# Far-home schedule for the expert value stream, and later loading of the MLA key and value weights

A Trainium2 kernel in raw Bass, reviewed for correctness before it was run.

## The reference

~~~python
import math
import jax, jax.numpy as jnp
from jax import lax
import numpy as np
D_MODEL = 1024
BATCH = 1
SEQ = 256
DEPTH = 2
CHUNK = 64
N_MIXERS = 2
N_CONV_LAYERS = (DEPTH + 1) // 2
N_MLA_LAYERS = DEPTH // 2
CONV_WIDTH = 31
MLA_HEADS = 8
MLA_NOPE = 128
MLA_ROPE = 64
MLA_V = 128
MLA_Q_RANK = 384
MLA_KV_RANK = 256
ROPE_THETA = 10000.0
Q_BLOCK = 128
PEER_HEADS = 8
PEER_N_KEYS = 128
PEER_N_EXPERTS = PEER_N_KEYS * PEER_N_KEYS
PEER_D_QUERY = 256
PEER_TOPK = 16
PEER_TOKEN_BLOCK = 128
LN_EPS = 1e-5
RMS_EPS = 1e-6
DEEPNORM_ALPHA = (2 * DEPTH) ** 0.25
DEEPNORM_BETA = (8 * DEPTH) ** -0.25
kernel_name = 'hybrid_conv_mla_peer_deepnorm'
def layer_norm(x, g, b):
    xf = x.astype(jnp.float32)
    mu = jnp.mean(xf, axis=-1, keepdims=True)
    var = jnp.mean(jnp.square(xf - mu), axis=-1, keepdims=True)
    y = (xf - mu) * lax.rsqrt(var + LN_EPS)
    return (y * g.astype(jnp.float32) + b.astype(jnp.float32)).astype(x.dtype)
def rms_norm(x, g):
    xf = x.astype(jnp.float32)
    y = xf * lax.rsqrt(jnp.mean(jnp.square(xf), axis=-1, keepdims=True) + RMS_EPS)
    return (y * g.astype(jnp.float32)).astype(x.dtype)
def rope_tables(positions):
    inv = 1.0 / (ROPE_THETA ** (jnp.arange(0, MLA_ROPE, 2, dtype=jnp.float32) / MLA_ROPE))
    ang = positions.astype(jnp.float32)[..., None] * inv
    return jnp.cos(ang), jnp.sin(ang)
def rotary(t, cos, sin):
    half = t.shape[-1] // 2
    t1, t2 = t[..., :half], t[..., half:]
    cos = cos.astype(t.dtype)
    sin = sin.astype(t.dtype)
    return jnp.concatenate([t1 * cos - t2 * sin, t2 * cos + t1 * sin], axis=-1)
def conv_module(x, w_in, b_in, w_dw, b_dw, ln_g, ln_b, w_out, b_out):
    h = x @ w_in + b_in
    a, gate = jnp.split(h, 2, axis=-1)
    h = a * jax.nn.sigmoid(gate)
    h = lax.conv_general_dilated(
        h, w_dw[:, None, :], window_strides=(1,), padding=[(CONV_WIDTH - 1, 0)],
        dimension_numbers=('NWC', 'WIO', 'NWC'), feature_group_count=D_MODEL) + b_dw
    h = jax.nn.silu(layer_norm(h, ln_g, ln_b))
    return h @ w_out + b_out
def mla_mixer(x, cos, sin, w_in, q_norm, kv_norm, w_uq, w_uk, w_uv, w_out):
    B, S, _ = x.shape
    c = x @ w_in
    c_q = rms_norm(c[..., :MLA_Q_RANK], q_norm)
    c_kv = rms_norm(c[..., MLA_Q_RANK:MLA_Q_RANK + MLA_KV_RANK], kv_norm)
    k_rope = rotary(c[..., MLA_Q_RANK + MLA_KV_RANK:], cos, sin)
    q = (c_q @ w_uq).reshape(B, S, MLA_HEADS, MLA_NOPE + MLA_ROPE)
    q_nope = q[..., :MLA_NOPE]
    q_rope = rotary(q[..., MLA_NOPE:], cos[:, :, None, :], sin[:, :, None, :])
    k_nope = (c_kv @ w_uk).reshape(B, S, MLA_HEADS, MLA_NOPE)
    v = (c_kv @ w_uv).reshape(B, S, MLA_HEADS, MLA_V)
    scale = (MLA_NOPE + MLA_ROPE) ** -0.5
    nb = S // Q_BLOCK
    key_chunk = jnp.arange(S) // CHUNK
    def to_blocks(t):
        return t.reshape(B, nb, Q_BLOCK, *t.shape[2:]).swapaxes(0, 1)
    def attend(args):
        qn, qr, start = args
        s = (jnp.einsum('bqhd,bkhd->bhqk', qn, k_nope)
             + jnp.einsum('bqhr,bkr->bhqk', qr, k_rope)).astype(jnp.float32) * scale
        q_chunk = (start + jnp.arange(Q_BLOCK)) // CHUNK
        mask = key_chunk[None, :] <= q_chunk[:, None]
        s = jnp.where(mask, s, jnp.finfo(jnp.float32).min)
        p = jax.nn.softmax(s, axis=-1).astype(v.dtype)
        return jnp.einsum('bhqk,bkhd->bqhd', p, v)
    starts = jnp.arange(nb, dtype=jnp.int32) * Q_BLOCK
    o = lax.map(attend, (to_blocks(q_nope), to_blocks(q_rope), starts))
    o = o.swapaxes(0, 1).reshape(B, S, MLA_HEADS * MLA_V)
    return o @ w_out
def peer(x, w_q, sub_keys, u, v):
    B, S, D = x.shape
    T = B * S
    xt = x.reshape(T, D)
    q = (xt @ w_q).reshape(T, PEER_HEADS, 2, PEER_D_QUERY // 2)
    s = jnp.einsum('thpd,pnd->thpn', q, sub_keys).astype(jnp.float32)
    sv, si = lax.top_k(s, PEER_TOPK)
    cand = sv[:, :, 0, :, None] + sv[:, :, 1, None, :]
    cv, ci = lax.top_k(cand.reshape(T, PEER_HEADS, PEER_TOPK * PEER_TOPK), PEER_TOPK)
    i1 = jnp.take_along_axis(si[:, :, 0, :], ci // PEER_TOPK, axis=-1)
    i2 = jnp.take_along_axis(si[:, :, 1, :], ci % PEER_TOPK, axis=-1)
    experts = (i1 * PEER_N_KEYS + i2).reshape(T, PEER_HEADS * PEER_TOPK)
    gates = jax.nn.softmax(cv, axis=-1).reshape(T, PEER_HEADS * PEER_TOPK).astype(x.dtype)
    nb = T // PEER_TOKEN_BLOCK
    def expert_block(args):
        xb, eb, gb = args
        ub = jnp.take(u, eb, axis=0)
        a = jax.nn.gelu(jnp.einsum('td,tkd->tk', xb, ub), approximate=False) * gb
        vb = jnp.take(v, eb, axis=0)
        return jnp.einsum('tk,tkd->td', a, vb)
    y = lax.map(expert_block, (xt.reshape(nb, PEER_TOKEN_BLOCK, D),
                               experts.reshape(nb, PEER_TOKEN_BLOCK, -1),
                               gates.reshape(nb, PEER_TOKEN_BLOCK, -1)))
    return y.reshape(B, S, D)
def setup_inputs(seed: int = 0) -> dict:
    key = jax.random.key(seed)
    ks = jax.random.split(key, 32)
    f32 = jnp.float32
    D, L, Lc, Lm = D_MODEL, DEPTH, N_CONV_LAYERS, N_MLA_LAYERS
    nrm = lambda k, shape, s: jax.random.normal(k, shape, f32) * s
    gain = lambda k, shape: 1.0 + 0.02 * jax.random.normal(k, shape, f32)
    x = jax.random.normal(ks[0], (BATCH, SEQ, D), f32)
    offsets = jax.random.randint(ks[1], (BATCH, 1), 0, 4096, dtype=jnp.int32)
    positions = offsets + jnp.arange(SEQ, dtype=jnp.int32)[None, :]
    return {
        'x': x,
        'positions': positions,
        'conv_w_in': nrm(ks[2], (Lc, D, 2 * D), D ** -0.5),
        'conv_b_in': nrm(ks[3], (Lc, 2 * D), 0.02),
        'conv_w_dw': nrm(ks[4], (Lc, CONV_WIDTH, D), CONV_WIDTH ** -0.5),
        'conv_b_dw': nrm(ks[5], (Lc, D), 0.02),
        'conv_ln_g': gain(ks[6], (Lc, D)),
        'conv_ln_b': nrm(ks[7], (Lc, D), 0.02),
        'conv_w_out': nrm(ks[8], (Lc, D, D), D ** -0.5 * DEEPNORM_BETA),
        'conv_b_out': nrm(ks[9], (Lc, D), 0.02),
        'mla_w_in': nrm(ks[10], (Lm, D, MLA_Q_RANK + MLA_KV_RANK + MLA_ROPE), D ** -0.5),
        'mla_q_norm': gain(ks[11], (Lm, MLA_Q_RANK)),
        'mla_kv_norm': gain(ks[12], (Lm, MLA_KV_RANK)),
        'mla_w_uq': nrm(ks[13], (Lm, MLA_Q_RANK, MLA_HEADS * (MLA_NOPE + MLA_ROPE)), MLA_Q_RANK ** -0.5),
        'mla_w_uk': nrm(ks[14], (Lm, MLA_KV_RANK, MLA_HEADS * MLA_NOPE), MLA_KV_RANK ** -0.5),
        'mla_w_uv': nrm(ks[15], (Lm, MLA_KV_RANK, MLA_HEADS * MLA_V), MLA_KV_RANK ** -0.5 * DEEPNORM_BETA),
        'mla_w_out': nrm(ks[16], (Lm, MLA_HEADS * MLA_V, D), (MLA_HEADS * MLA_V) ** -0.5 * DEEPNORM_BETA),
        'peer_w_q': nrm(ks[17], (L, D, PEER_HEADS * PEER_D_QUERY), D ** -0.5),
        'peer_sub_keys': nrm(ks[18], (L, 2, PEER_N_KEYS, PEER_D_QUERY // 2), (PEER_D_QUERY // 2) ** -0.5),
        'peer_u': nrm(ks[19], (L, PEER_N_EXPERTS, D), D ** -0.5),
        'peer_v': nrm(ks[20], (L, PEER_N_EXPERTS, D), DEEPNORM_BETA),
        'ln1_g': gain(ks[21], (L, D)),
        'ln1_b': nrm(ks[22], (L, D), 0.02),
        'ln2_g': gain(ks[23], (L, D)),
        'ln2_b': nrm(ks[24], (L, D), 0.02),
    }
def reference(x, positions, conv_w_in, conv_b_in, conv_w_dw, conv_b_dw, conv_ln_g, conv_ln_b,
              conv_w_out, conv_b_out, mla_w_in, mla_q_norm, mla_kv_norm, mla_w_uq, mla_w_uk,
              mla_w_uv, mla_w_out, peer_w_q, peer_sub_keys, peer_u, peer_v,
              ln1_g, ln1_b, ln2_g, ln2_b):
    cos, sin = rope_tables(positions)
    for i in range(DEPTH):
        j = i // N_MIXERS
        if i % N_MIXERS == 0:
            mix = conv_module(x, conv_w_in[j], conv_b_in[j], conv_w_dw[j], conv_b_dw[j],
                              conv_ln_g[j], conv_ln_b[j], conv_w_out[j], conv_b_out[j])
        else:
            mix = mla_mixer(x, cos, sin, mla_w_in[j], mla_q_norm[j], mla_kv_norm[j],
                            mla_w_uq[j], mla_w_uk[j], mla_w_uv[j], mla_w_out[j])
        x = layer_norm(DEEPNORM_ALPHA * x + mix, ln1_g[i], ln1_b[i])
        ff = peer(x, peer_w_q[i], peer_sub_keys[i], peer_u[i], peer_v[i])
        x = layer_norm(DEEPNORM_ALPHA * x + ff, ln2_g[i], ln2_b[i])
    return x
_drawn_inputs = setup_inputs
def setup_inputs(seed=0):
    import zlib
    import numpy as np
    out = dict(_drawn_inputs(seed))
    spreads = {}
    factors = {'mla_q_norm': 8.0, 'mla_kv_norm': 8.0}
    for name, (base, spread) in spreads.items():
        noise = np.random.default_rng([zlib.crc32(name.encode()), seed]).standard_normal(out[name].shape)
        drawn = base * np.exp(spread * noise) if base else spread * noise
        out[name] = __import__('jax').numpy.asarray(drawn.astype(out[name].dtype))
    for name, factor in factors.items():
        out[name] = (out[name] * factor).astype(out[name].dtype)
    return out
~~~

## The kernel before

This version passed the check below.

Parts that the change does not touch are left out, as marked.

~~~python
from contextlib import ExitStack
import concourse.bass as bass
from concourse import mybir
F32 = mybir.dt.float32
F32R = mybir.dt.float32r
F16 = mybir.dt.float16
I32 = mybir.dt.int32
U32 = mybir.dt.uint32
ACT = mybir.ActivationFunctionType
ALU = mybir.AluOpType
AX = mybir.AxisListType
P = 128
D = 1024
T = 256
HALVES = T // P
KD = D // P
DEPTH = 2
ALPHA = float((2 * DEPTH) ** 0.25)
LN_EPS = 1e-5
RMS_EPS = 1e-6
TAPS = 31
PAD = TAPS - 1
ROW = PAD + T + 2
PE_CHUNKS = (5, 6)
POOL_CHUNK = 7
DIAG_LOADS = 4
DIAG_AT = (3, 5, 7, 9, 11, 13)
ROWS_AT, COPY_AT = 20, 20
LANES = ((0, 1), (2, 3))
SHARED, SHARED_TAPS = 4, 22
AHEAD = 12
GLU_AT = {28: 2, 42: 3, 56: 4, 70: 5, 84: 6, 98: 7}
PRODUCTS = 6
GROUPS = 4
PER_GROUP = KD // GROUPS
HEADS = 8
NOPE, ROPE = 128, 64
Q_RANK, KV_RANK = 384, 256
KQ, KKV = Q_RANK // P, KV_RANK // P
CHUNK = 64
SCALE = float((NOPE + ROPE) ** -0.5)
MASKED = -1e30
PH = 8
NKEYS = 128
TOPK = 16
HP = 2 * PH
LOWEST = -3.0e38
RING = 3
BANKS = 4
EARLY = 40
EXP_AT = 27
PICK_LOWS = (25, 31)
TALL, WIDE = 4, 4
CANDS = TALL * TOPK + (TOPK - TALL) * WIDE
BATCH = 8
BATCHES = T // BATCH
PER_BATCH = 2
GATE_SCALE = 2.0 ** 15
assert EARLY + PER_BATCH * BATCHES <= NKEYS
OUT_HIGHS = (0, 1, 2, 3, 4, 5, 7, 8)
OUT_LAG, OUT_WHOLE, OUT_TURN = 2, 2, 3
ANGLES_AT = (16, 24, 32, 40)
TRIG_AT = 56
WEIGHTS_AT = (94, 98, 102, 106, 110, 114)
STREAM = [("conv_in", 2 * KD), ("conv_out", KD), ("wq0", HP), ("u0", NKEYS), ("v0", NKEYS),
          ("mla_in", KQ + KKV + 1), ("mla_out", KD), ("wq1", HP), ("u1", NKEYS), ("v1", NKEYS)]
FIRST, BLOCKS = {}, {}
_g = 0
for _name, _n in STREAM:
    FIRST[_name], BLOCKS[_name] = _g, _n
    _g += _n
LEAD = {"wq0": 4, "mla_in": KQ + KKV + 1, "wq1": 4}
LEAD_COLS = 512
PROJECTED = {"wq0": KD}
PROJECTED["u0"] = PROJECTED["wq0"] + HP - LEAD["wq0"]
PROJECTED["wq1"] = PROJECTED["u0"] + NKEYS
PROJECTED["u1"] = PROJECTED["wq1"] + HP - LEAD["wq1"]
PARTS = 2
PART = KD // PARTS
X_PARTS = 4
X_PART = KD // X_PARTS
SPLITS_BEFORE = [X_PARTS + HALVES * GROUPS + HALVES * PARTS * _n for _n in range(2 * DEPTH - 1)]
C_BIN, C_BDW, C_LNG, C_LNB, C_TAPS = 0, 2 * KD, 3 * KD, 4 * KD, 5 * KD
CONV_COLS = 5 * KD + KD * TAPS
M_FREQ = KQ + KKV
MLA_COLS = KQ + KKV + 1
LN_ROWS = [3, 2, 2, 2]
TAIL = 8
TURN_AFTER = 2
GROW_FROM, GROW_EVERY = 72, 9
FAR = {}
def far(name, n, slot):
    FAR[FIRST[name] + n] = slot
for _n, _room in enumerate((91, 99, 107, 44, 52)):
    far("conv_out", RING + _n, _room)
for _n, _room in enumerate((64, 75, 83, 0)):
    far("wq0", _n, _room)
V_FAR = (32, 40, 48, 56, 64, 0, 8, 16, 24)
for _layer in range(DEPTH):
    for _i in range(GROW_FROM, NKEYS + (LEAD["mla_in"] if _layer == 0 else 0)):
        _k = (_i - GROW_FROM) % (len(V_FAR) + RING)
        if _k < len(V_FAR):
            far(f"v{_layer}", _i, V_FAR[_k])
for _n, _room in enumerate((74, 82, 90, 12, 100)):
    far("mla_out", RING + _n, _room)
for _n, _room in enumerate((112, 120, 0, 20)):
    far("wq1", _n, _room)
OUT_LOWS_POOL = [FIRST["conv_out"] + _n for _n in (1, 2, 3, 4, 5, 7)]
USED_BEFORE = {}
_last = {}
for _c in range(_g):
    _home = ("far", FAR[_c]) if _c in FAR else _c % RING
    if _home in _last and (_c not in FAR or _last[_home] >= _c - 2 * (len(V_FAR) + RING)):
        USED_BEFORE[_c] = _last[_home] + 1
    _last[_home] = _c
def last_high(c):
    n = c - FIRST["v0"] if c < FIRST["mla_in"] else c - FIRST["v1"]
    return c + RING + max(0, n - GROW_FROM + 1) // GROW_EVERY
def bank_of(n):
    return (n + RING) % BANKS
def gated_tokens(n):
    return min(T, BATCH * ((n - EARLY) // PER_BATCH + 1))
def program(nc, x_rows, x_cols, positions, conv_par, diag, mla_par, ln_par, keys, w_uq, w_uk, w_uv,
            blocks, out):
    with ExitStack() as ctx:
        def sb(name, shape, dtype=F32):
            return ctx.enter_context(nc.sbuf_tensor(name, shape, dtype))
        def sem(name):
            return ctx.enter_context(nc.semaphore(name))
        big_at = -(-nc.sbuf_base // 32) * 32
        big = sb("big", [P, NKEYS, T])
        far_homes = nc.alloc_sbuf_tensor_at("far_homes", [P, NKEYS, T], F32R, offset=big_at)
        raw = sb("raw", [P, RING, D])
        high = sb("high", [P, RING, D], F32R)
        low = sb("low", [P, RING, D], F32R)
        xT_high = sb("xT_high", [P, KD, T], F32R)
        xT_low = sb("xT_low", [P, KD, T], F32R)
        x = sb("x", [P, HALVES, D])
        aux = sb("aux", [P, 3 * D])
        iota = sb("iota", [P, P])
        ident = sb("ident", [P, P])
        ones = sb("ones", [P, P])
        index2 = sb("index2", [P, BATCHES, 2, BATCH, 2], F16)
        gate2 = sb("gate2", [P, BATCHES, 2, BATCH, 2], F16)
        iota16 = sb("iota16", [P, P], F16)
        warm = sb("warm", [P, 4])
        stats = sb("stats", [P, 64])
        mla_p = sb("mla_p", [P, MLA_COLS])
        work = ctx.enter_context(nc.psum_tensor("work", [P, 4, 512], F32))
        y = ctx.enter_context(nc.psum_tensor("y", [P, 4, 512], F32))
        def room(slot, width, dtype=None):
            flat = big[:].rearrange("p b t -> p (b t)")[:, slot * T:slot * T + width]
            return flat if dtype is None else flat.bitcast(dtype)
        xT_in = room(0, KD * T).rearrange("p (k t) -> p k t", k=KD)
        conv_p = room(8, CONV_COLS)
# ... lines 156 to 159 left out
        row_stats = room(10, 64)
        diagonals = room(60, len(PE_CHUNKS) * TAPS * P).rearrange("p (c m) -> p c m", m=TAPS * P)
        products = room(0, PRODUCTS * T).rearrange("p (s t) -> p s t", t=T)
        pool_sums = room(40, 2 * T).rearrange("p (s t) -> p s t", s=2)
# ... lines 164 to 205 left out
        att_st = room(72, 64)
        uq_w = room(74, 12 * KQ * P).rearrange("p (j k c) -> p j k c", k=KQ, c=P)
        uk_w = room(92, HEADS * KKV * P).rearrange("p (j k c) -> p j k c", k=KKV, c=P)
        uv_w = room(100, KKV * D).rearrange("p (k n) -> p k n", n=D)
        k_masked = room(108, 2 * T).rearrange("p (q t) -> p q t", q=2)
        landed = [sem(f"block_landed_{s}") for s in range(RING)]
# ... lines 212 to 218 left out
        first_low = sem("first_half_block_low")
        diag_in = [sem(f"diagonals_in_{c}") for c in range(len(PE_CHUNKS))]
        conv_par_in = sem("conv_parameters_in")
        keys_in = sem("keys_in")
        x_in = sem("x_in")
        ln_in = [sem(f"ln_rows_in_{n}") for n in range(2 * DEPTH)]
        w_uq_in = sem("query_weights_in")
        w_ukv_in = sem("key_and_value_weights_in")
        mla_par_in = sem("mla_parameters_in")
        consts = sem("constants_made")
        pool_fill = sem("pool_fill")
        a_high = sem("a_high_made")
        a_low = sem("a_low_made")
        x_ready = [sem("x_half_0_normalised"),
                   sem("x_half_1_normalised")]
# ... lines 234 to 411 left out
        def _(pe):
            def wait_low(c):
                pe.wait_ge(low_made[c % RING], c // RING + 1)
            def project_block(name, c, splits=None, release=False):
# ... lines 416 to 418 left out
                if name[0] == "u":
                    out_ = work[:, bank_of(c - first), 0:T]
                    if c >= first + BANKS:
                        pe.wait_ge(emptied, c - BANKS + 1 - first + PROJECTED[name])
                elif name == "conv_in":
                    out_ = work[:, c % BANKS, 0:T]
                    if c >= BANKS:
                        chunk, gate = divmod(c - BANKS, 2)
                        pe.wait_ge(emptied if gate else glu_ok, chunk + 1)
                else:
                    out_ = work[:, c % RING, 0:T]
                    full = first + LEAD.get(name, 0)
# ... lines 431 to 433 left out
                for k in range(KD):
                    if splits is not None and k % X_PART == 0:
                        wait_xT(splits + k // X_PART)
                        if k == 0:
                            pe.wait_ge(first_low, 1)
                        elif k == PART:
                            wait_low(c)
                    cols = slice(k * P, (k + 1) * P)
                    for n, (w, m) in enumerate(((w_high, xT_high), (w_high, xT_low), (w_low, xT_high))):
                        mm = nc.tensor.matmul(out_, w[:, cols], m[:, k, :],
                                              start=(k == 0 and n == 0),
                                              stop=(k == KD - 1 and n == 2))
                    if release and k == RING - 1:
                        mm.then_inc(xT_free, 1)
                mm.then_inc(block_used, 1)
            def project(name, lo=0, hi=None, splits=None):
                first = FIRST[name]
                for c in range(first + lo, first + (hi or BLOCKS[name])):
                    project_block(name, c, splits if c == first else None)
            def lead(name, norm, h, blocks, width, out_):
                rows = slice(h * P, (h + 1) * P)
                for m in blocks:
                    c = FIRST[name] + m
# ... lines 457 to 459 left out
                    for n_in in range(D // width):
                        k = (m - blocks[0]) * (D // width) + n_in
                        if k % PART == 0:
                            wait_xT(SPLITS_BEFORE[norm] + PARTS * h + k // PART + 1)
                        cols = slice(n_in * width, (n_in + 1) * width)
                        for n, (a, w) in enumerate(((xT_high, w_high), (xT_high, w_low), (xT_low, w_high))):
                            mm = nc.tensor.matmul(out_, a[:, k, rows], w[:, cols],
                                                  start=(k == 0 and n == 0),
                                                  stop=(k == KD - 1 and n == 2))
                    if h == HALVES - 1:
                        mm.then_inc(block_used, 1)
                return mm
            def turn_rows(dst, src, n):
                for j in range(n):
                    cols = slice(j * P, (j + 1) * P)
                    mm = nc.tensor.transpose(dst[:, cols], src[:, cols], ident[:])
                return mm
            def combine_block(a_slot, c, start, stop, halves=range(HALVES), sides=range(2)):
                w_high, w_low = high_at(c), low_at(c)
                for h in halves:
                    rows = slice(h * P, (h + 1) * P)
                    for n, (a, v) in enumerate(((xT_high, w_high), (xT_high, w_low), (xT_low, w_high))):
                        for m in sides:
                            mm = nc.tensor.matmul(y[:, 2 * h + m, :], a[:, a_slot, rows],
                                                  v[:, m * 512:(m + 1) * 512],
                                                  start=(start and n == 0), stop=(stop and n == 2))
                if HALVES - 1 in halves and 1 in sides:
                    mm.then_inc(block_used, 1)
                return mm
            def combine_second_half(part, norm, blocks, turn_after, wait_block=None):
                for n in blocks:
                    if wait_block is not None:
                        wait_block(n)
                    mm = part(n, (1,), (0,))
                mm.then_inc(y_left, 1)
                for i, n in enumerate(blocks):
                    if i == turn_after and norm < 2 * DEPTH - 1:
                        turn_half(norm, 0)
                    part(n, (1,), (1,))
            def combine_tail(first, norm, wait_block, whole, wait_half=None):
                def part(n, halves, sides=range(2)):
                    return combine_block(n, first + n, whole and n == 0, n == TAIL - 1, halves, sides)
                for n in range(TAIL):
                    wait_block(first + n)
# ... lines 504 to 506 left out
            def turn_half(n, h):
                for k in range(KD):
                    if h == 0 and k == 0:
                        pe.wait_ge(x_ready[0], n + 1)
                    elif h == 1 and k % PART == 0:
                        pe.wait_ge(x_ready[1], PARTS * n + k // PART + 1)
                    mm = nc.tensor.transpose(work[:, 2 * h + k // 4, (k % 4) * P:(k % 4 + 1) * P],
# ... lines 514 to 532 left out
            for c, k in enumerate(PE_CHUNKS):
                pe.wait_ge(glu_ok, k + 1)
                pe.wait_ge(diag_in[c], 16 * DIAG_LOADS)
                for w in range(TAPS):
                    mm = nc.tensor.matmul(y[:, c, 0:T], diagonals[:, c, w * P:(w + 1) * P],
                                          padded[:, k, w:w + T], start=(w == 0), stop=(w == TAPS - 1))
                    if c == 1 and w == ROWS_AT:
                        pe.wait_ge(emptied, KD)
                        pe.wait_ge(glu_ok, KD)
# ... lines 542 to 555 left out
                n = c - FIRST["conv_out"]
                wait_low(c)
                if n % PER_GROUP == 0:
                    wait_xT(X_PARTS + n // PER_GROUP + 1)
                if n in (2, 4):
                    to_columns(1, n // 2 - 1)
            def wait_conv_half(n):
                if n % PER_GROUP == 0:
                    wait_xT(X_PARTS + GROUPS + n // PER_GROUP + 1)
            to_columns(0, 0)
            to_columns(0, 1)
            combine_tail(FIRST["conv_out"], 0, wait_conv, True, wait_conv_half)
            for layer in range(DEPTH):
                if layer == 1:
                    latents, keys_ = range(0, 4), range(4, LEAD["mla_in"])
                    lead("mla_in", 1, 0, latents, LEAD_COLS, y[:, 0, :]).then_inc(lead_mm, 1)
                    turn_half(1, 1)
                    lead("mla_in", 1, 1, latents, LEAD_COLS, y[:, 2, :])
                    lead("mla_in", 1, 0, keys_, KV_RANK, y[:, 1, 0:KV_RANK]).then_inc(lead_mm, 1)
                    pe.wait_ge(q_rows_ok, 1)
                    turn_rows(work[:, 0, :], lat_rows[:, 0, 0:LEAD_COLS], 4).then_inc(lat_turned, 1)
                    lead("mla_in", 1, 1, keys_, KV_RANK, y[:, 3, 0:KV_RANK])
                    pe.wait_ge(q_rows_ok, 2)
                    turn_rows(work[:, 1, :], lat_rows[:, 1, 0:LEAD_COLS], 4).then_inc(lat_turned, 1)
                    pe.wait_ge(kv_rows_ok, 1)
                    turn_rows(y[:, 0, :], lat_rows[:, 0, LEAD_COLS:], KKV).then_inc(lat_turned, 1)
                    pe.wait_ge(lat_q_ok, 2)
                    pe.wait_ge(w_uq_in, 16 * 3)
                    for j in range(12 + HEADS):
                        if j >= 4:
                            pe.wait_ge(small_ok, j - 3)
                        if j == 2:
                            pe.wait_ge(kv_rows_ok, 2)
                            turn_rows(y[:, 2, :], lat_rows[:, 1, LEAD_COLS:], KKV).then_inc(lat_turned, 1)
                        if j == 12:
                            pe.wait_ge(lat_kv_ok, 2)
                            pe.wait_ge(w_ukv_in, 16 * 3)
                        w, chunks, k0 = (uq_w[:, j], KQ, 0) if j < 12 else (uk_w[:, j - 12], KKV, KQ)
                        for k in range(chunks):
                            mm = nc.tensor.matmul(work[:, j % 4, 0:T], w[:, k, :], latent_n[:, k0 + k, :],
                                                  start=(k == 0), stop=(k == chunks - 1))
                        mm.then_inc(small_mm, 1)
                    def att_scores(h):
                        if h >= 2:
                            pe.wait_ge(att_m, h - 1)
                        for q in range(HALVES):
                            n = (q + 1) * P
                            cols = slice(q * P, q * P + n)
                            rows = slice(q * P, (q + 1) * P)
                            nc.tensor.matmul(work[:, h % 2, cols], queries[:, 4 + h, rows],
                                             keys_n[:, h, 0:n], start=True, stop=False)
                            mm = nc.tensor.matmul(work[:, h % 2, cols], q_turned[:, h // 2, rows],
                                                  k_masked[:, h % 2, 0:n], start=False, stop=True)
                        mm.then_inc(att_s, 1)
                    def att_out(h):
                        pe.wait_ge(att_p, h + 1)
                        if h >= 1:
                            pe.wait_ge(att_c, h)
                        for q in range(3):
                            mm = nc.tensor.transpose(work[:, 2, q * P:(q + 1) * P],
                                                     probs[:, h % 2, q * P:(q + 1) * P], ident[:])
                        mm.then_inc(att_t, 1)
                    def att_mix(h):
                        pe.wait_ge(att_c, h + 1)
                        if h == 0:
                            pe.wait_ge(value_ok[0], 1)
                            pe.wait_ge(value_ok[1], 1)
                        if h >= 1:
                            pe.wait_ge(att_l, h)
                        for q, key, start, stop in ((0, 0, True, True), (1, 0, True, False), (1, 1, False, True)):
                            mm = nc.tensor.matmul(work[:, 3, q * P:(q + 1) * P],
                                                  values[:, key, h * P:(h + 1) * P],
                                                  probsT[:, h % 2, (q + key) * P:(q + key + 1) * P],
# ... lines 629 to 634 left out
                    for h in range(HALVES):
                        for m in range(2):
                            for k in range(KKV):
                                mm = nc.tensor.matmul(y[:, 2 * h + m, :],
                                                      latent_n[:, KQ + k, h * P:(h + 1) * P],
                                                      uv_w[:, k, m * 512:(m + 1) * 512],
                                                      start=(k == 0), stop=(k == KKV - 1))
                        mm.then_inc(value_mm, 1)
# ... lines 643 to 649 left out
                    for h in range(HEADS):
# ... lines 651 to 653 left out
                        if h >= OUT_LAG:
                            k = h - OUT_LAG
                            wait_head(k)
                            out_part(k, (0, 1) if k < OUT_WHOLE else (0,))
                        att_mix(h)
                    wait_head(HEADS - 2)
# ... lines 660 to 679 left out
                for h in range(HALVES):
                    for j in range(HP):
                        if j % 4 == 0 and h == 1:
                            pe.wait_ge(score_ok, 8 * layer + j // 4 + 1)
                        mm = nc.tensor.matmul(y[:, j // 4, (j % 4) * P:(j % 4 + 1) * P],
# ... lines 685 to 696 left out
                def spread(b):
# ... lines 698 to 703 left out
                    for t in range(BATCH):
                        cols = slice(t % 4 * NKEYS, (t % 4 + 1) * NKEYS)
                        for part in range(2):
                            token = slice(t * NKEYS, (t + 1) * NKEYS)
                            mm = nc.tensor.matmul(y[:, 2 * q + t // 4, cols], onehots[:, q, 2, token],
                                                  onehots[:, q, part, token],
# ... lines 710 to 712 left out
                for c in range(u0 + EARLY, u0 + NKEYS):
                    project_block(f"u{layer}", c, release=(c == u0 + NKEYS - 1))
                    b, odd = divmod(c - u0 - EARLY, PER_BATCH)
                    if odd and b < BATCHES:
                        spread(b)
                pe.wait_ge(gated, batches_before(layer + 1))
# ... lines 719 to 721 left out
                def wait_both(c):
                    wait_low(c)
                    pe.wait_ge(a_low, c + 1 - first + NKEYS * layer)
                for c in range(first, end_of[v] - TAIL):
                    wait_both(c)
# ... lines 727 to 729 left out
        def _(act):
            A = nc.scalar.activation
# ... lines 732 to 751 left out
            def ln_rows(n, rows=None):
                for r in rows or range(LN_ROWS[n]):
                    act.dma_start(aux[:, r * D:(r + 1) * D],
                                  ln_par[n, r:r + 1, :].to_broadcast([P, D])).then_inc(ln_in[n], 16)
# ... lines 756 to 794 left out
            for t in range(2 * KD):
# ... lines 796 to 803 left out
                make_high(t + RING)
            for n in range(len(DIAG_AT), DIAG_LOADS * len(PE_CHUNKS)):
                load_diagonals(n)
            for h in range(HALVES):
# ... lines 808 to 815 left out
            for w in range(TAPS):
# ... lines 817 to 820 left out
                if w >= PRODUCTS:
                    act.wait_ge(pool_step, 1 if w == PRODUCTS else max(2, w - PRODUCTS - 1))
                bias = conv_p[:, C_BDW + POOL_CHUNK:C_BDW + POOL_CHUNK + 1] if w == 0 else 0.0
                A(products[:, w % PRODUCTS, :], padded[:, POOL_CHUNK, w:w + T], ACT.Identity,
                  bias=bias, scale=tap(POOL_CHUNK, w)).then_inc(product_ok, 1)
# ... lines 826 to 832 left out
            def silu(h, g):
# ... lines 834 to 840 left out
                act.wait_ge(silu_ok, GROUPS * h + g + 1)
                ks = slice(PER_GROUP * g, PER_GROUP * (g + 1))
                A(xT_high[:, ks, h * P:(h + 1) * P], group_bank(h, g), ACT.Copy).then_inc(xT_hi_ok, 1)
            for h in range(HALVES):
                for g in range(GROUPS):
                    silu(h, g)
                    if g == 1 or (h, g) == (0, 3):
                        make_high(rounded[0])
            highs_to(FIRST["wq0"] + LEAD["wq0"] - 1)
            for layer in range(DEPTH):
                if layer == 1:
# ... lines 852 to 876 left out
                    for j in range(12 + HEADS):
                        act.wait_ge(small_mm, j + 1)
                        dst = queries[:, j, :] if j < 12 else keys_n[:, j - 12, :]
                        A(dst, work[:, j % 4, 0:T], ACT.Copy).then_inc(small_ok, 1)
                    def exps(h):
                        act.wait_ge(att_m, h + 1)
                        for q in range(HALVES):
                            cols = slice(q * P, q * P + (q + 1) * P)
                            n = 4 * (h % 2) + q
                            mm = A(probs[:, h % 2, cols], probs[:, h % 2, cols], ACT.Exp,
# ... lines 887 to 906 left out
                for h in range(HALVES):
                    if h == 0:
                        act.wait_ge(lead_mm, (1, 4)[layer])
                    else:
                        act.wait_ge(block_used, full)
                    A(lead_rows[:, h, :], y[:, 2 * h, :], ACT.Copy).then_inc(lead_copied, 1)
# ... lines 913 to 929 left out
                    bank = work[:, bank_of(n), 0:T]
                    if n < EARLY:
                        A(big[:, n, :], bank, ACT.Gelu).then_inc(emptied, 1)
                        return
                    here = gated_tokens(n)
                    if here < T:
                        A(big[:, n, here:T], bank[:, here:T], ACT.Gelu)
                    A(bank[:, 0:here], bank[:, 0:here], ACT.Gelu).then_inc(late_ok, 1)
                def split_after(c):
                    act.wait_ge(block_used, c + 1)
                    make_high(c + RING)
                for n in range(EARLY):
                    if n == EXP_AT:
                        act.wait_ge(expo_in, layer + 1)
                        A(cand_v, cand_v, ACT.Exp).then_inc(expo_ok, 1)
                    gelu(n)
                    if n + 1 < EARLY:
                        split_after(u0 + n + 1)
                act.wait_ge(chosen_ok, layer + 1)
                split_after(u0 + EARLY)
                def place(b):
                    done = EARLY + PER_BATCH * b
                    act.wait_ge(spread_ok, batches_before(layer) + b + 1)
                    A(big[:, done:, b * BATCH:(b + 1) * BATCH], spread_gates(b)[:, done:, :],
                      ACT.Copy, scale=1.0 / GATE_SCALE).then_inc(placed, 1)
                for n in range(EARLY, NKEYS - 1):
                    gelu(n)
                    b, odd = divmod(n - EARLY, PER_BATCH)
                    if odd and b < BATCHES:
                        place(b)
                    if n + 1 < NKEYS - 1:
                        split_after(u0 + n + 1)
                v0 = FIRST[f"v{layer}"]
                def a_hi(c):
                    A(xT_high[:, (c - v0) % KD, :], big[:, c - v0, :], ACT.Copy).then_inc(a_high, 1)
                def mla_weights(n):
                    if n < 3:
                        js = slice(4 * n, 4 * n + 4)
                        act.wait_ge(a_low, 74 + 18)
                        act.dma_start(uq_w[:, js], w_uq[:, js]).then_inc(w_uq_in, 16)
                    elif n < 5:
                        js = slice(4 * (n - 3), 4 * (n - 3) + 4)
                        act.wait_ge(a_low, 92 + 8)
                        act.dma_start(uk_w[:, js], w_uk[:, js]).then_inc(w_ukv_in, 16)
                    else:
                        act.wait_ge(a_low, 100 + 8)
                        act.dma_start(uv_w, w_uv).then_inc(w_ukv_in, 16)
                act.wait_ge(gated, batches_before(layer + 1))
                act.wait_ge(xT_free, layer + 1)
                for c in range(v0, v0 + RING):
                    a_hi(c)
                split_after(u0 + NKEYS - 1)
                gelu(NKEYS - 1)
                ln_rows(2 * layer + 1)
                if layer == 0:
                    for dst, src in ((pos_i, positions.to_broadcast([P, T])), (mla_p[:], mla_par)):
                        act.dma_start(dst, src).then_inc(mla_par_in, 16)
                act.wait_ge(emptied, PROJECTED[f"u{layer}"] + NKEYS)
                end = end_of[f"v{layer}"]
                for c in range(v0, end - TAIL):
                    if layer == 0 and c == v0 + TRIG_AT:
                        act.wait_ge(ang_ok, 1)
                        A(sinT[0:P // 2], angle[0:P // 2], ACT.Sin)
                        A(sinT[P // 2:P], angle[P // 2:P], ACT.Sin, scale=-1.0)
                        A(cosT, turns, ACT.Sin).then_inc(trig_ok, 1)
                    if layer == 0 and c - v0 in WEIGHTS_AT:
                        mla_weights(WEIGHTS_AT.index(c - v0))
                    act.wait_ge(block_used, c + 1)
                    a_hi(c + RING)
                    highs_to(last_high(c))
                for c in range(end - TAIL + RING, end):
                    a_hi(c)
                highs_to(end - 1)
                if layer + 1 < DEPTH:
                    highs_to(FIRST["mla_in"] + 3)
                    norm_and_split(2 * layer + 1, end_of["mla_in"] - 1)
                else:
                    for h in range(HALVES):
                        std(2 * layer + 1, h)
        @block.vector
        def _(dve):
            V = nc.vector
            count = [0]
            def step(ins):
                count[0] += 1
                ins.then_inc(v_step, 1)
                dve.wait_ge(v_step, count[0])
            def step_before(ins):
                count[0] += 1
                ins.then_inc(v_step, 1)
                if count[0] > 1:
                    dve.wait_ge(v_step, count[0] - 1)
            def low_stage(a, b):
                for c in range(a, b):
                    make_low(dve, V, c)
            def layer_norm(n, h, end, bias_in=False):
                xs, ys = x[:, h, :], y[:, 2 * h:2 * h + 2, :].rearrange("p b n -> p (b n)")
                sides = [slice(m * D // 2, (m + 1) * D // 2) for m in range(2)]
                def add(cols):
                    if bias_in:
                        return V.tensor_tensor(xs[:, cols], xs[:, cols], ys[:, cols], ALU.add)
                    return V.scalar_tensor_tensor(xs[:, cols], xs[:, cols], ALPHA, ys[:, cols],
                                                  ALU.mult, ALU.add)
                def measure(m):
                    return V.bn_stats(stats[:, 12 * h + 6 * m:12 * h + 6 * m + 6], xs[:, sides[m]])
                def centre(cols):
                    step(V.scalar_tensor_tensor(xs[:, cols], xs[:, cols], stats[:, 24 + 2 * h:25 + 2 * h],
                                                aux[:, 0:D][:, cols], ALU.subtract, ALU.mult))
                def scale(cols):
                    V.scalar_tensor_tensor(xs[:, cols], xs[:, cols], stats[:, 32 + h:33 + h],
                                           aux[:, D:2 * D][:, cols], ALU.mult,
                                           ALU.add).then_inc(x_ready[h], 1)
                whole = slice(0, D)
                if h == 0:
                    dve.wait_ge(ln_in[n], 16 * LN_ROWS[n])
                    dve.wait_ge(y_half, n + 1)
                    step(add(whole))
                    measure(0)
                else:
                    dve.wait_ge(y_left, n + 1)
                    step(add(sides[0]))
# ... lines 1051 to 1055 left out
                V.tensor_scalar(stats[:, 28 + h:29 + h], stats[:, 25 + 2 * h:26 + 2 * h], LN_EPS,
                                None, ALU.add).then_inc(var_ok, 1)
                centre(whole if h == 0 else sides[0])
                dve.wait_ge(std_ok, HALVES * n + h + 1)
                step(V.reciprocal(stats[:, 32 + h:33 + h], stats[:, 30 + h:31 + h]))
                if h == 0:
                    scale(whole)
                else:
                    scale(sides[0])
                    centre(sides[1])
                    scale(sides[1])
            def split_xT(n, h):
                for part in range(PARTS):
                    dve.wait_ge(xT_hi_ok, SPLITS_BEFORE[n] + PARTS * h + part + 1)
                    at = (slice(None), slice(PART * part, PART * (part + 1)), slice(h * P, (h + 1) * P))
                    V.tensor_tensor(xT_low[at],
                                    work[:, 2 * h + part, :].rearrange("p (k t) -> p k t", t=P),
                                    xT_high[at].bitcast(F32), ALU.subtract).then_inc(xT_lo_ok, 1)
            def select(layer):
                dve.wait_ge(score_ok, 8 * (layer + 1))
                def top16(lanes, values, indices):
                    best = [values[:, j * TOPK:(j + 1) * TOPK] for j, _, _ in lanes]
                    place = [indices[:, j * TOPK:(j + 1) * TOPK] for j, _, _ in lanes]
                    for (_, row, _), top in zip(lanes, best):
                        step_before(V.max(top[:, 0:8], row))
                    for (_, row, rest), top, at in zip(lanes, best, place):
                        V.max_index(at[:, 0:8], top[:, 0:8], row)
                        step_before(V.match_replace(rest, top[:, 0:8], row, LOWEST))
                    for (_, _, rest), top in zip(lanes, best):
                        step_before(V.max(top[:, 8:16], rest))
                    for (_, _, rest), top, at in zip(lanes, best, place):
                        step_before(V.max_index(at[:, 8:16], top[:, 8:16], rest))
# ... lines 1088 to 1219 left out
            def combine(layer):
                v0, end = FIRST[f"v{layer}"], end_of[f"v{layer}"]
                def a_lo(c):
                    dve.wait_ge(a_high, c - v0 + NKEYS * layer + 1)
                    V.tensor_tensor(xT_low[:, (c - v0) % KD, :], big[:, c - v0, :],
                                    xT_high[:, (c - v0) % KD, :].bitcast(F32),
                                    ALU.subtract).then_inc(a_low, 1)
                for c in range(v0, v0 + RING):
                    a_lo(c)
# ... lines 1229 to 1327 left out
            for g in range(GROUPS):
                if g != 1:
                    dve.wait_ge(rows_mm, max(g, 1))
                for h in range(HALVES):
                    last = measure_rows(h, g)
# ... lines 1333 to 1483 left out
TWO_PI_PARTS = _two_pi_parts()
def kernel(x, positions, conv_w_in, conv_b_in, conv_w_dw, conv_b_dw, conv_ln_g, conv_ln_b,
# ... lines 1486 to 1523 left out
    mla_in = np.concatenate([moving(np.concatenate(
        [w[:, :Q_RANK], np.tile(w[:, r0:r0 + half], 2), np.tile(w[:, r0 + half:r0 + ROPE], 2)], axis=1)),
# ... lines 1526 to 1535 left out
    mla_par = np.concatenate([per_channel(arr["mla_q_norm"][0]), per_channel(arr["mla_kv_norm"][0]),
                              np.tile(freq, 4)[:, None]], axis=1)
# ... lines 1538 to 1563 left out
    aps = {k: nc.dram_tensor(k, v.shape, mybir.dt.from_np(v.dtype), kind="ExternalInput").ap()
           for k, v in ins.items()}
    out = nc.dram_tensor("out", (HALVES, P, D), F32, kind="ExternalOutput").ap()
# ... lines 1567 to 1572 left out
~~~

## The change

The combine phase rounds value blocks ahead of the matmuls into parts of `big` whose activations have already been consumed. The change starts this run-ahead earlier and grows it faster, with `GROW_FROM, GROW_EVERY = 63, 8`. It fills the rooms in ascending order and takes room 64 only after the three ring blocks, so that its activations are consumed first. The key and value up-projection weights move out of the combine loop to the end of the layer, as two whole transfers instead of three.

~~~diff
--- before.py
+++ after.py
@@ -60,9 +60,9 @@
 OUT_HIGHS = (0, 1, 2, 3, 4, 5, 7, 8)
 OUT_LAG, OUT_WHOLE, OUT_TURN = 2, 2, 3
 ANGLES_AT = (16, 24, 32, 40)
 TRIG_AT = 56
-WEIGHTS_AT = (94, 98, 102, 106, 110, 114)
+WEIGHTS_AT = (94, 100, 106)
 STREAM = [("conv_in", 2 * KD), ("conv_out", KD), ("wq0", HP), ("u0", NKEYS), ("v0", NKEYS),
           ("mla_in", KQ + KKV + 1), ("mla_out", KD), ("wq1", HP), ("u1", NKEYS), ("v1", NKEYS)]
 FIRST, BLOCKS = {}, {}
 _g = 0
@@ -86,22 +86,25 @@
 MLA_COLS = KQ + KKV + 1
 LN_ROWS = [3, 2, 2, 2]
 TAIL = 8
 TURN_AFTER = 2
-GROW_FROM, GROW_EVERY = 72, 9
+GROW_FROM, GROW_EVERY = 63, 8
 FAR = {}
 def far(name, n, slot):
     FAR[FIRST[name] + n] = slot
 for _n, _room in enumerate((91, 99, 107, 44, 52)):
     far("conv_out", RING + _n, _room)
 for _n, _room in enumerate((64, 75, 83, 0)):
     far("wq0", _n, _room)
-V_FAR = (32, 40, 48, 56, 64, 0, 8, 16, 24)
+V_FAR = (0, 8, 16, 24, 32, 40, 48, 56)
+V_FAR_LATE = 64
 for _layer in range(DEPTH):
     for _i in range(GROW_FROM, NKEYS + (LEAD["mla_in"] if _layer == 0 else 0)):
-        _k = (_i - GROW_FROM) % (len(V_FAR) + RING)
+        _k = (_i - GROW_FROM) % (len(V_FAR) + RING + 1)
         if _k < len(V_FAR):
             far(f"v{_layer}", _i, V_FAR[_k])
+        elif _k == len(V_FAR) + RING:
+            far(f"v{_layer}", _i, V_FAR_LATE)
 for _n, _room in enumerate((74, 82, 90, 12, 100)):
     far("mla_out", RING + _n, _room)
 for _n, _room in enumerate((112, 120, 0, 20)):
     far("wq1", _n, _room)
@@ -109,14 +112,14 @@
 USED_BEFORE = {}
 _last = {}
 for _c in range(_g):
     _home = ("far", FAR[_c]) if _c in FAR else _c % RING
-    if _home in _last and (_c not in FAR or _last[_home] >= _c - 2 * (len(V_FAR) + RING)):
+    if _home in _last and (_c not in FAR or _last[_home] >= _c - 2 * (len(V_FAR) + RING + 1)):
         USED_BEFORE[_c] = _last[_home] + 1
     _last[_home] = _c
 def last_high(c):
     n = c - FIRST["v0"] if c < FIRST["mla_in"] else c - FIRST["v1"]
-    return c + RING + max(0, n - GROW_FROM + 1) // GROW_EVERY
+    return min(_g - 1, c + RING + max(0, n - GROW_FROM + 1) // GROW_EVERY)
 def bank_of(n):
     return (n + RING) % BANKS
 def gated_tokens(n):
     return min(T, BATCH * ((n - EARLY) // PER_BATCH + 1))
@@ -588,9 +591,9 @@
                             pe.wait_ge(kv_rows_ok, 2)
                             turn_rows(y[:, 2, :], lat_rows[:, 1, LEAD_COLS:], KKV).then_inc(lat_turned, 1)
                         if j == 12:
                             pe.wait_ge(lat_kv_ok, 2)
-                            pe.wait_ge(w_ukv_in, 16 * 3)
+                            pe.wait_ge(w_ukv_in, 16 * 2)
                         w, chunks, k0 = (uq_w[:, j], KQ, 0) if j < 12 else (uk_w[:, j - 12], KKV, KQ)
                         for k in range(chunks):
                             mm = nc.tensor.matmul(work[:, j % 4, 0:T], w[:, k, :], latent_n[:, k0 + k, :],
                                                   start=(k == 0), stop=(k == chunks - 1))
@@ -962,19 +965,15 @@
                 v0 = FIRST[f"v{layer}"]
                 def a_hi(c):
                     A(xT_high[:, (c - v0) % KD, :], big[:, c - v0, :], ACT.Copy).then_inc(a_high, 1)
                 def mla_weights(n):
-                    if n < 3:
-                        js = slice(4 * n, 4 * n + 4)
-                        act.wait_ge(a_low, 74 + 18)
-                        act.dma_start(uq_w[:, js], w_uq[:, js]).then_inc(w_uq_in, 16)
-                    elif n < 5:
-                        js = slice(4 * (n - 3), 4 * (n - 3) + 4)
-                        act.wait_ge(a_low, 92 + 8)
-                        act.dma_start(uk_w[:, js], w_uk[:, js]).then_inc(w_ukv_in, 16)
-                    else:
-                        act.wait_ge(a_low, 100 + 8)
-                        act.dma_start(uv_w, w_uv).then_inc(w_ukv_in, 16)
+                    js = slice(4 * n, 4 * n + 4)
+                    act.wait_ge(a_low, 74 + 18)
+                    act.dma_start(uq_w[:, js], w_uq[:, js]).then_inc(w_uq_in, 16)
+                def key_weights():
+                    act.wait_ge(a_low, 100 + 8)
+                    act.dma_start(uk_w, w_uk).then_inc(w_ukv_in, 16)
+                    act.dma_start(uv_w, w_uv).then_inc(w_ukv_in, 16)
                 act.wait_ge(gated, batches_before(layer + 1))
                 act.wait_ge(xT_free, layer + 1)
                 for c in range(v0, v0 + RING):
                     a_hi(c)
@@ -1002,8 +1001,9 @@
                 highs_to(end - 1)
                 if layer + 1 < DEPTH:
                     highs_to(FIRST["mla_in"] + 3)
                     norm_and_split(2 * layer + 1, end_of["mla_in"] - 1)
+                    key_weights()
                 else:
                     for h in range(HALVES):
                         std(2 * layer + 1, h)
         @block.vector
~~~

## The check

The check is the build for the chip, then a run in the instruction-level simulator with its race detector on. The run must end, and the outputs must be finite and agree with the reference within bounds. The ways it can end:

A. it passes
B. a data race: two accesses to the same memory (SBUF, PSUM or DRAM) that nothing orders, a PSUM bank conflict among them
C. a semaphore race: a wait that different increments can meet, or an increment or clear that is not ordered with a wait and can change what the wait sees
D. deadlock or hang: instructions wait on each other for ever, whether the build finds the cycle, the simulator stops, or the run times out
E. NaN or inf turns up in an output or on the way
F. wrong values: finite, but they differ from the reference by more than the check allows
G. a read of memory that was never written or still holds another tile's data, or an access out of bounds
H. the build refuses the kernel: no space, an operand or instruction that the hardware rules do not allow, or a check of the builder such as low-precision accumulation
I. the chip stops the program with an error

## The review, before the run

**Far homes against live activations.** A far home appears to span eight slots of `big`, high first and low after it. At step n, ACT has waited `block_used, c + 1`, and PE ran block n only after `a_low` reached n+1. Block 63 takes slot 0 at n=60, and block 70 takes slot 56 at n=67, which needs 64 consumed slots while 68 are known. Both are safe.

Room 64 is the tight one. At n=70 `last_high` already adds one, since (70-63+1)//8 = 1, so blocks 73 and 74 are both rounded there. Only `a_low >= 71` is implied, while slots 64..71 need 72. The high part, taken as slots 64..67, needs 68. The low part is written by DVE, which ran `a_lo` for 71 two steps earlier. The raw ring adds an order: raw 74 reuses the raw slot of 71, so it loads after low 71, made at step 68 beside `a_lo(71)`. This holds without an explicit wait.

**Home reuse.** The pattern is eight far, three ring, one late, so the period stays 12. Every steady-state home is last used by block m-12. The lookahead at n=119 is 3 + 57//8 = 10, below 12, so `USED_BEFORE` never names a block beyond the one just waited for. The first ring blocks, 71 to 73, reuse the homes of 60 to 62. The 24-block window in `USED_BEFORE` is unchanged (8+3+1 = 9+3).

**Tail residency.** Blocks 120..127 sit in two ring homes and rooms 64, 0, 8, 16, 24, 32. These are eight distinct places, as `combine_tail` needs.

**mla_in.** Its blocks now take rooms 40, 48, 56 and then the three ring homes. Blocks 4 and 5 still reuse the homes of v0 blocks 120 and 121, as before. Both are released before `turn_half(norm, 0)`, so the norm sees no new cycle. `mla_out` blocks 1 and 2 now wait for `mla_in` blocks 4 and 5. They are likely rounded after every lead.

`lat_rows` is written while blocks 0..2 are still needed for half 1, so it must lie outside slots 40..63. Its room is not shown. `latent_n` is written only after `lat_turned`, which PE signals after the half-1 latents.

**Overshoot.** In layer 0 the loop now ends at `last_high` = 287+3+7 = 297, inside `mla_in`; before, it ended at 295. On ACT `highs_to` appears to be a running counter, so `highs_to(end - 1)` does nothing and 299 follows. In layer 1 the value would be 583, and `min(_g - 1, ...)` clips it to 581. The DVE side calls `low_stage(a, b)` with explicit ranges that are not shown. A literal start at `end` would round 296 and 297 twice. This is the least trusted place.

**Weights.** `w_uq_in` still gets three transfers for `16 * 3`. `w_ukv_in` gets two for `16 * 2`, the full sum. `key_weights()` runs once, in layer 0, after `a_low >= 108` covers slots 92..107. `uk_w` and `w_uk` were sliced alike, so the whole shapes match. PE waits at j == 12, before both the key and value products. `mla_out` reuses those rooms only after that. ACT waits for nothing that PE would owe it there.

**Trig.** ACT reads `angle` and `turns` at step 56, before the first far write at 60. `sinT` and `cosT` cannot lie in slots 0..71, because the old rooms already covered all of them.

**Numerics.** The arithmetic and accumulation order are unchanged.

Chances: A 78%, B 9%, C 2%, D 5%, E 1%, F 2%, G 1%, H 1%, I 1%.

Forecast: A

## The result

The version passed the check. It also gave the right result on a Trainium2 chip.

## An earlier try

An earlier version of this change deadlocked:

~~~text
DeadlockException: Deadlock detected!
simulate(): machine quiescent with 37 timeline(s) still parked — deadlock:
  core 0 I-15480: parked on DeviceAcquire { device: Engine { engine: PE, component: WAIT_STAGE }, role: OTHER, parts: DeviceParts { mask: 65535, mode: 0 } }
  core 0 I-15480: parked on SemWait { wait: SyncWait { sync_type: semaphore, id: 131, ant_name: Some("a_low_made"), wait_mode: sem_ge_imm, wait_value: Some(251), wait_reg: None }, receive_overhead_ns: 29 }
  core 0 I-15481: parked on DeviceAcquire { device: Engine { engine: PE, component: WAIT_STAGE }, role: OTHER, parts: DeviceParts { mask: 65535, mode: 0 } }
  core 0 I-15482: parked on DeviceAcquire { device: Engine { engine: PE, component: WAIT_STAGE }, role: OTHER, parts: DeviceParts { mask: 65535, mode: 0 } }
  core 0 I-15483: parked on DeviceAcquire { device: Engine { engine: PE, component: WAIT_STAGE }, role: OTHER, parts: DeviceParts { mask: 65535, mode: 0 } }
  core 0 I-15484: parked on DeviceAcquire { device: Engine { engine: PE, component: WAIT_STAGE }, role: OTHER, parts: DeviceParts { mask: 65535, mode: 0 } }
[cut]
~~~

From that version to this one:

~~~diff
--- before.py
+++ after.py
@@ -112,19 +112,19 @@
 USED_BEFORE = {}
 _last = {}
 for _c in range(_g):
     _home = ("far", FAR[_c]) if _c in FAR else _c % RING
     if _home in _last and (_c not in FAR or _last[_home] >= _c - 2 * (len(V_FAR) + RING + 1)):
         USED_BEFORE[_c] = _last[_home] + 1
     _last[_home] = _c
 def last_high(c):
     n = c - FIRST["v0"] if c < FIRST["mla_in"] else c - FIRST["v1"]
-    return c + RING + max(0, n - GROW_FROM + 1) // GROW_EVERY
+    return min(_g - 1, c + RING + max(0, n - GROW_FROM + 1) // GROW_EVERY)
 def bank_of(n):
     return (n + RING) % BANKS
 def gated_tokens(n):
     return min(T, BATCH * ((n - EARLY) // PER_BATCH + 1))
 def program(nc, x_rows, x_cols, positions, conv_par, diag, mla_par, ln_par, keys, w_uq, w_uk, w_uv,
             blocks, out):
     with ExitStack() as ctx:
         def sb(name, shape, dtype=F32):
             return ctx.enter_context(nc.sbuf_tensor(name, shape, dtype))
~~~

## Which parts matter

Each of these was run through the same check:

- the change without its part at lines 64 to 64 (from `WEIGHTS_AT = (94, 98, 102, 106, 110, 114)`) of the kernel before: was refused by the build ("IndexError: slice (Some(12), Some(16), None) for dimension 1 is out of range [0, 12] for [128, 12, 3, 128] /   line 1569, in kernel: program(nc, *rest, {k: aps[k] for k in names}, out) /   line 732, in program: @block.scalar")
- the change without its part at lines 592 to 592 (from `pe.wait_ge(w_ukv_in, 16 * 3)`) of the kernel before: deadlocked ("DeadlockException: Deadlock detected! / simulate(): machine quiescent with 77 timeline(s) still parked — deadlock: /   core 0 I-17403: parked on SemWait { wait: SyncWait { sync_type: semaphore, id: 181, ant_name: Some("small_projection"), wait_mode: sem_ge_imm, wait_value: Some(13), wait_reg: None }, receive_overhead_ns: 8 }")
- the change without its part at lines 966 to 1006 (from `if n < 3:`) of the kernel before: deadlocked ("DeadlockException: Deadlock detected! / simulate(): machine quiescent with 77 timeline(s) still parked — deadlock: /   core 0 I-17400: parked on SemWait { wait: SyncWait { sync_type: semaphore, id: 181, ant_name: Some("small_projection"), wait_mode: sem_ge_imm, wait_value: Some(13), wait_reg: None }, receive_overhead_ns: 8 }")

## Why

The run ended, its outputs agreed, no race was reported, and the result was right on a chip. The places below are in order of risk.

**The clip in `last_high`.** The earlier try differs from this version only in that line, so it decides. The stream has 582 blocks, 0 to 581, and v1 starts at 454. Unclipped, trip n=117 gives 571+3+6 = 580. Trip 118 gives 572+3+7 = 582, and trip 119 gives 583. The old constants reached exactly 573+3+5 = 581.

- ACT, in trip 118, first runs `a_hi(c + RING)` for block 121 and then `highs_to(last_high(c))`. The call for block 122 comes in the next trip. `a_high` therefore stands at 128+122 = 250.
- DVE's `a_lo` for block 122 waits for `a_high` 251, so `a_low` also stands at 250.
- PE's `pe.wait_ge(a_low, c + 1 - first + NKEYS * layer)` asks for 251 at block 122. The tool printed that wait: `a_low_made`, `wait_value: Some(251)`.

PE thus waits for DVE, DVE for ACT, and ACT, by inference, for block 582, which nothing loads. The message is cut and the body of `make_high` is left out, so which of ACT or DVE stuck first is not printed. The count fits a stop at trip 118, the first trip over the end. `min(_g - 1, ...)` removes blocks 582 and 583.

**Key and value weights.** `key_weights()` adds 16 twice to `w_ukv_in`, and PE asks for `16 * 2` at j == 12. The two transfers share a semaphore. The wait is for their full sum, which the Trainium skill ("DMA: Bandwidth & Descriptors") requires, since partial values do not say which bytes landed.

With the old `16 * 3` kept, the run deadlocked. PE stands at j == 12 before the matmuls that would signal for the thirteenth time. ACT, after twelve copies, waits for 13, and the tool printed `small_projection` with 13.

With the old loader kept, three entries in `WEIGHTS_AT` load only query weights. `w_ukv_in` stays at 0, and the same wait for 13 was printed.

**Query weights.** Three entries in `WEIGHTS_AT` match `4 * n:4 * n + 4` over 12 blocks. With six entries, n=3 gives 12:16, and the build refused exactly that slice.

**Weights over live activations.** `uk_w` and `uv_w` fill slots 92 to 107, and `act.wait_ge(a_low, 100 + 8)` covers the last reader of slot 107.

**Far homes over live activations.** Each home appears to take eight slots, high part first.

- Block 63 takes slot 0 at trip 60.
- Block 70 takes slot 56 at trip 67, which needs 64 consumed where 68 are known.
- Block 74 takes slot 64 at trip 70. Its high part needs 68 consumed where 71 are known. Its low part is written by DVE after raw 74 has landed, and raw 74 loads after low 71, made behind `a_lo(71)`.

The ascending order, with `V_FAR_LATE` at its end, creates that margin. In the old order with the new `GROW_FROM`, block 67 would take slot 64 at trip 64. Only 65 would be known consumed where the high part needs 68, so a late `a_lo` could have read rounded weights. This slip was not run.

**Home reuse.** The period stays 8+3+1 = 12 and the largest lookahead is 10. In the combine loop a home's previous block is therefore never ahead of the one ACT has just waited for. Had the extra 1 been left out of the modulus, the late branch could never be taken; not run.

**Not settled.** The room constants, `GROW_FROM` and `GROW_EVERY` were not left out one by one. The order for slots 68 to 71 rests on DVE's own sequence together with the order that the raw ring adds, partly in lines left out. Layer 0's overshoot to block 297 is shown harmless by the runs, not by the code as printed.

## On a chip

This version also gave the right result on a Trainium2 chip, so the pass carried over in that run. It does not cover every timing: the order between ACT's early rounding and DVE's last reads of `big` is argued from the code and drew no race report, but nothing shown stresses it with slower or faster transfers.

## The review in hindsight

The forecast was right. Two counts decided it. One was the weight count: "`w_ukv_in` gets two for `16 * 2`, the full sum". The other was the overshoot: "In layer 1 the value would be 583, and `min(_g - 1, ...)` clips it to 581". Two of the three runs with parts left out deadlocked at the first of these places, and the earlier try at the second; the third run was refused by the build over `WEIGHTS_AT`.

The work on room 64 also holds up. It separates the high part, safe by the semaphore, from the low part, ordered through the raw ring, and says that the latter "holds without an explicit wait" of its own.

One modest weakness is the ranking. The review named layer 0's overshoot, 296 and 297, as the least trusted place, and gave the clip half a sentence. It did not say what the clip prevents. The loop count shows it: trip 118 already asks for block 582, past the end of the stream, and ACT's next `a_hi` comes after that request. No run shown failed at layer 0's overshoot. The DVE ranges behind that worry are in lines left out, so the doubt itself was fair.

## What to carry to other kernels

When a lookahead is made to start earlier or grow faster, work out its value on the last trips of the last stream, and clip it to the last block that exists. The lookahead of the earlier try here ran two blocks past the end, and the run hung.

When transfers on a semaphore are merged or moved, recount the increments, every wait on them and the length of the table that drives the issue. Each of the three, left as it was, stopped this kernel.
